# A change to a kernel

A Trainium2 kernel in Tile for eight cores. Each change is traced through the code before it is run; then its result is given, and at the end why.

## The inputs

From the reference program:

~~~python
D_MODEL = 2048
BATCH = 1
SEQ = 512
DEPTH = 1
RET_HEADS = 8
RET_QK_DIM = 128
RET_V_DIM = 128
RET_QK_WIDTH = RET_HEADS * RET_QK_DIM
RET_WIDTH = RET_HEADS * RET_V_DIM
CONV_WIDTH = D_MODEL // 2
CONV_GROUPS = 8
CONV_K = 3
CHUNK = 128
N_BRANCH = 2
ROPE_BASE = 10000.0
EPS = 1e-6
COL_SIZES = (RET_QK_WIDTH, RET_QK_WIDTH, RET_WIDTH, RET_WIDTH,
             CONV_WIDTH, CONV_WIDTH, CONV_WIDTH, CONV_WIDTH,
             N_BRANCH * D_MODEL)
COL_SPLITS = tuple(int(c) for c in np.cumsum(COL_SIZES)[:-1])
IN_COLS = int(sum(COL_SIZES))
BRANCH_WIDTH = RET_WIDTH
kernel_name = "hybrid_retention_shortconv_gated_block"
_drawn_inputs = setup_float32
def setup_float32(seed: int = 0) -> dict:
    key = jax.random.key(0)
    ks = jax.random.split(key, 12)
    f32 = jnp.float32
    x = jax.random.normal(ks[0], (BATCH, SEQ, D_MODEL), f32)
    norm_gain = 1.0 + 0.02 * jax.random.normal(ks[1], (DEPTH, D_MODEL), f32)
    w_in = jax.random.normal(ks[2], (DEPTH, D_MODEL, IN_COLS), f32) * D_MODEL ** -0.5
    base_logit = jnp.log(2.0 ** (5.0 + jnp.arange(RET_HEADS, dtype=f32)) - 1.0)
    decay_logit_fwd = base_logit[None] + 0.1 * jax.random.normal(ks[3], (DEPTH, RET_HEADS), f32)
    decay_logit_bwd = base_logit[None] + 0.1 * jax.random.normal(ks[4], (DEPTH, RET_HEADS), f32)
    ret_gn_gain = 1.0 + 0.02 * jax.random.normal(ks[5], (DEPTH, RET_WIDTH), f32)
    conv_w = jax.random.normal(ks[6], (DEPTH, CONV_K, CONV_WIDTH), f32) * CONV_K ** -0.5
    w_branch = jax.random.normal(ks[7], (DEPTH, N_BRANCH, BRANCH_WIDTH, D_MODEL), f32) * BRANCH_WIDTH ** -0.5
    w_out = jax.random.normal(ks[8], (DEPTH, D_MODEL, D_MODEL), f32) * D_MODEL ** -0.5
    final_gain = 1.0 + 0.02 * jax.random.normal(ks[9], (D_MODEL,), f32)
    return {"x": x, "norm_gain": norm_gain, "w_in": w_in,
            "decay_logit_fwd": decay_logit_fwd, "decay_logit_bwd": decay_logit_bwd,
            "ret_gn_gain": ret_gn_gain, "conv_w": conv_w, "w_branch": w_branch,
            "w_out": w_out, "final_gain": final_gain}
def setup_float32(seed=0):
    import zlib
    import numpy as np
    out = dict(_drawn_inputs(seed))
    spreads = {}
    factors = {'norm_gain': 3.16, 'ret_gn_gain': 8.0, 'final_gain': 2.784}
    for name, (base, spread) in spreads.items():
        noise = np.random.default_rng([zlib.crc32(name.encode()), seed]).standard_normal(out[name].shape)
        drawn = base * np.exp(spread * noise) if base else spread * noise
        out[name] = __import__('jax').numpy.asarray(drawn.astype(out[name].dtype))
    for name, factor in factors.items():
        out[name] = (out[name] * factor).astype(out[name].dtype)
    return out
def setup_inputs():
    return {k: jnp.asarray(v).astype(jnp.bfloat16) for k, v in setup_float32(0).items()}
~~~

## The kernel

This version passes the check below.

~~~python
import numpy as np
from concourse import bass, mybir
from concourse.libnrt import PhysicalAddress
from concourse.masks import make_identity
from concourse.replica_groups import get_dma_mask_from_physical, logical_to_physical_core_id
F32 = mybir.dt.float32
BF16 = mybir.dt.bfloat16
ACT = mybir.ActivationFunctionType
OP = mybir.AluOpType
AX = mybir.AxisListType
ENG = mybir.EngineType
S = 512
D = 2048
NK = 16
EPS = 1e-6
SET_LN_EXP = "natural_log_exp_and_others"
SET_TANH = "exp_and_others"
LOCAL = [0, 1, 8, 9, 2, 10]
SHARED = [3, 4, 5, 6, 7, 11, 12, 13, 14, 15]
KORDER = LOCAL + SHARED
TA = 384
TB = S - TA
def input_shard_spec():
    return {}
def _rope_tables():
    pos = np.arange(S, dtype=np.float32)
    inv = (np.float32(10000.0) ** (-np.arange(0, 128, 2, dtype=np.float32) / 128)).astype(np.float32)
    ang = inv[:, None] * pos[None, :]
    cos, sin = np.cos(ang), np.sin(ang)
    return (
        np.concatenate([cos, cos], 0).astype(np.float32),
        np.concatenate([-sin, sin], 0).astype(np.float32),
    )
def kernel(tc, ins, outs):
    nc = tc.nc
    out = outs[0]
    pid = nc.partition_id()
    groups = [list(range(8))]
    x, w_in = ins["x"], ins["w_in"]
    cos_np, sin_np = _rope_tables()
    cos_d = nc.inline_tensor(cos_np, name="rope_cos")
    sin_d = nc.inline_tensor(sin_np, name="rope_sin")
    mm = nc.tensor.matmul
    act = nc.scalar.activation
    tt = nc.vector.tensor_tensor
    ts = nc.vector.tensor_scalar
    stt = nc.vector.scalar_tensor_tensor
    with (
        tc.sbuf_pool(name="big", bufs=1) as big,
        tc.sbuf_pool(name="wk", bufs=1) as wk,
        tc.psum_pool(name="ps", bufs=1) as ps,
    ):
        xs = [big.tile([128, 4, 256], BF16, name=f"xs{i}") for i in range(3)]
        rows = big.tile([128, 1024], BF16, name="rows")
        hL = {k: big.tile([128, S], BF16, name=f"hL{k}") for k in LOCAL}
        hs_own = big.tile([128, 10, 64], BF16, name="hs_own")
        hs_all = big.tile([128, 8, 10, 64], BF16, name="hs_all")
        rb_own = big.tile([128, 64], F32, name="rb_own")
        rb_all = big.tile([128, 8, 64], F32, name="rb_all")
        wA = [big.tile([128, 6, 128], BF16, name=f"wA{k}") for k in range(NK)]
        wB = [big.tile([128, 4, 2, 128], BF16, name=f"wB{k}") for k in range(4)]
        wm = [big.tile([128, 4, 2, 256], BF16, name=f"wm{k}", tag=f"wm{k}") for k in range(4)]
        wbr = [big.tile([128, 8, 256], BF16, name=f"wbr{i}") for i in range(2)]
        wo = big.tile([128, NK, 256], BF16, name="wo")
        br_all = [big.tile([128, 8, S], BF16, name=f"br_all{i}") for i in range(2)]
        mg_all = [big.tile([128, 8, 2, n], BF16, name=f"mg_all{i}") for i, n in enumerate((TA, TB))]
        fin_all = [big.tile([128, 8, 136], F32, name=f"fin_all{i}") for i in range(4)]
        xc = big.tile([128, 4, 256], BF16, name="xc")
        rb = rb_all[:].rearrange("p r t -> p (r t)")
        def b16(nm, n=S, tag=None):
            return wk.tile([128, n], BF16, name=nm, tag=tag or nm)
        def f32(nm, n=S, tag=None):
            return wk.tile([128, n], F32, name=nm, tag=tag or nm)
        bank_n = [0]
        def bank(i, dt=F32, n=S):
            bank_n[0] += 1
            return ps.tile([128, n], dt, name=f"b{i}_{bank_n[0]}", tag=f"b{i}")
        ident = b16("ident", 128)
        make_identity(nc, ident[:])
        for t in range(4):
            (nc.gpsimd if t == 3 else nc.vector).memset(fin_all[t][:], 0.0)
        shared = [rb_all, hs_all, *br_all, *mg_all, *fin_all]
        with (
            tc.collective(replica_groups=groups, shared_outs=[t[:] for t in shared], sems=10) as cc,
            tc.manual_schedule(engines={ENG.PE, ENG.Activation, ENG.DVE, ENG.Pool, ENG.SP}),
        ):
            def bcast(i, dst, src, pattern):
                inc = cc.remote_dma_broadcast_einops(dst[:], src[:], remote_sem=cc.sems[i], repeat=pattern)
                cc.wait_inc(cc.sems[i], inc, acquire=[dst[:]])
            def send_to_rank0(i, dst, src):
                for arm in tc.SwitchCoreId([ENG.Pool], n=128):
                    rank = arm.logical % 8
                    to = logical_to_physical_core_id(arm.logical - rank, arm.node_id_4)
                    pa = PhysicalAddress.from_phys(to)
                    mask = get_dma_mask_from_physical(arm.pa.phys, to)
                    use = sum(1 << e for e in [e for e in range(16) if mask >> e & 1][:8])
                    cc.remote_dma(
                        dst[:, rank, :],
                        src[:],
                        remote_sem=cc.sems[i],
                        pid=pa.pnc,
                        routing_id=pa.rid,
                        dma_engine_mask=use,
                    )
                    if rank == 0:
                        cc.wait_inc(cc.sems[i], 64, acquire=[dst[:]])
            gsm = wk.tile([16, 128], BF16, name="gsm")
            csm = wk.tile([4, 128], BF16, name="csm")
            def load_strip(i, c0, eng):
                eng.dma_start(out=xs[i][:], in_=x[0, :, c0 : c0 + 256].rearrange("(b p) d -> p b d", p=128))
            def load_wA(k, eng):
                r = w_in[0, k * 128 : (k + 1) * 128, 0:8192].rearrange("p (j c) -> p j c", j=8)
                eng.dma_start(out=wA[k][:], in_=r[:, 0:6, bass.ds(pid * 128, 128)])
            def load_wB(q, eng):
                r = w_in[0, q * 512 : (q + 1) * 512, 0:8192].rearrange("(k p) (j c) -> p k j c", p=128, j=8)
                for g in range(2):
                    eng.dma_start(out=wB[q][:, :, g, :], in_=r[:, :, 6 + g, bass.ds(pid * 128, 128)])
            load_strip(0, 0, nc.sync)
            nc.scalar.dma_start(out=gsm[:], in_=ins["norm_gain"][0, :].rearrange("(k p) -> k p", p=128))
            load_strip(1, 1024, nc.sync)
            load_wA(0, nc.scalar)
            for h in range(2):
                nc.scalar.dma_start(
                    out=rows[h * 64 : (h + 1) * 64, :], in_=x[0, bass.ds(pid * 64, 64), h * 1024 : (h + 1) * 1024]
                )
            load_wA(1, nc.sync)
            load_wA(8, nc.sync)
            for h in range(2):
                nc.sync.dma_start(
                    out=xs[2][:, :, h * 128 : (h + 1) * 128],
                    in_=x[0, :, h * 1024 + 256 : h * 1024 + 384].rearrange("(b p) d -> p b d", p=128),
                )
            for k in (9, 2, 10):
                load_wA(k, nc.sync)
            lgt = wk.tile([128, 2], BF16, name="lgt")
            for i, nm in enumerate(("decay_logit_fwd", "decay_logit_bwd")):
                nc.gpsimd.dma_start(out=lgt[:, i : i + 1], in_=ins[nm][0:1, bass.ds(pid, 1)].broadcast_to([128, 1]))
            nc.gpsimd.dma_start(out=csm[0:3, :], in_=ins["conv_w"][0, :, bass.ds(pid * 128, 128)])
            nc.gpsimd.dma_start(out=csm[3:4, :], in_=ins["ret_gn_gain"][:, bass.ds(pid * 128, 128)])
            onesf = f32("onesf", 128)
            nc.gpsimd.memset(onesf[:], 1.0)
            ones = b16("ones", 128)
            nc.gpsimd.memset(ones[:], 1.0)
            eps = f32("eps", 1)
            nc.gpsimd.memset(eps[:], EPS)
            ub = b16("ub", S + 2)
            nc.gpsimd.memset(ub[:, 0:1], 0.0)
            nc.gpsimd.memset(ub[:, S + 1 : S + 2], 0.0)
            diff = f32("diff", 896)
            nc.gpsimd.iota(diff[:], [[1, 896]], base=-384, channel_multiplier=-1, allow_small_or_imprecise_dtypes=True)
            nc.scalar.preload_act_table_set(SET_LN_EXP)
            i2 = f32("i2", 64)
            tt(i2[:], ident[:, 0:64], ident[:, 64:128], OP.add)
            perm = b16("perm", 128)
            nc.vector.tensor_copy(perm[:, 0:64], ident[:, 64:128])
            nc.vector.tensor_copy(perm[:, 64:128], ident[:, 0:64])
            accA = [bank(2 + i) for i in range(6)]
            gT = f32("gT", 16)
            cT = f32("cT", 4)
            def rhs_of(k, r0=0, r1=8):
                if k in hL:
                    return hL[k][:, r0 * 64 : r1 * 64]
                return hs_all[:, r0:r1, SHARED.index(k), :]
            def as_out(ap, k):
                return ap if k in hL else ap.rearrange("p (r t) -> p r t", t=64)
            def step_a(k):
                for i in range(6):
                    mm(
                        as_out(accA[i][:], k),
                        wA[k][:, i, :],
                        rhs_of(k),
                        start=k == KORDER[0],
                        stop=k == KORDER[-1],
                    )
            tpn = [0]
            def transp(k):
                si, off = {0: (0, 0), 1: (0, 128), 8: (1, 0), 9: (1, 128), 2: (2, 0), 10: (2, 128)}[k]
                tp = bank(tpn[0] % 2, BF16)
                tpn[0] += 1
                for b in range(4):
                    nc.tensor.transpose(tp[:, b * 128 : (b + 1) * 128], xs[si][:, b, off : off + 128], ident[:])
                ts(hL[k][:], tp[:], gT[:, k : k + 1], None, OP.mult)
            pt = bank(0, BF16, 16)
            nc.tensor.transpose(pt[:], gsm[:], ident[0:16, 0:16])
            tpn[0] += 1
            nc.vector.tensor_copy(gT[:], pt[:])
            transp(0)
            transp(1)
            step_a(0)
            sp = bank(tpn[0] % 2, BF16, 640)
            tpn[0] += 1
            for i in range(5):
                nc.tensor.transpose(sp[:, i * 128 : (i + 1) * 128], rows[:, (3 + i) * 128 : (4 + i) * 128], ident[:])
            spv = sp[:].rearrange("p (i h t) -> p i h t", i=5, h=2)
            for h in range(2):
                tt(
                    hs_own[:, h * 5 : (h + 1) * 5, :],
                    spv[:, :, h, :],
                    gT[:, h * 8 + 3 : h * 8 + 8].unsqueeze(2).broadcast_to([128, 5, 64]),
                    OP.mult,
                )
            bcast(0, hs_all, hs_own, "R p k t -> S p R k t")
            nc.gpsimd.memset(wA[3][0:1, 0, 0:2], 0.0)
            sqj = b16("sqj", 1024)
            ssq = f32("ssq", 1)
            act(sqj[:], rows[:], ACT.Square, accum_out=ssq[:])
            ssd = f32("ssd", 64)
            ts(ssd[:], i2[:], ssq[:], None, OP.mult)
            step_a(1)
            sb = bank(tpn[0] % 2, F32, 64)
            tpn[0] += 1
            mm(sb[:], onesf[:], ssd[:], start=True, stop=True)
            rbl = f32("rbl", 64)
            act(rbl[:], sb[:], ACT.Ln, scale=1.0 / D, bias=eps[:])
            act(rb_own[:], rbl[:], ACT.Exp, scale=-0.5)
            bcast(1, rb_all, rb_own, "R p t -> S p R t")
            transp(8)
            transp(9)
            step_a(8)
            transp(2)
            step_a(9)
            transp(10)
            step_a(2)
            step_a(10)
            pt2 = bank(tpn[0] % 2, BF16, 4)
            nc.tensor.transpose(pt2[:], csm[:], ident[0:4, 0:4])
            ts(cT[:], pt2[:], 0.5, None, OP.mult)
            cos, sin = f32("cos"), f32("sin")
            fgain = b16("fgain", 256)
            for k in SHARED[:6]:
                load_wA(k, nc.sync)
            nc.sync.dma_start(out=cos[:], in_=cos_d[:, :])
            nc.sync.dma_start(out=sin[:], in_=sin_d[:, :])
            for k in SHARED[6:]:
                load_wA(k, nc.sync)
            for q in range(4):
                load_wB(q, nc.sync)
            for q in range(4):
                r = w_in[0, q * 512 : (q + 1) * 512, 8192:12288].rearrange("(k p) (b d) -> p k b d", p=128, b=2)
                for b in range(2):
                    nc.sync.dma_start(out=wm[q][:, :, b, :], in_=r[:, :, b, bass.ds(pid * 256, 256)])
            for b in (1, 0):
                nc.sync.dma_start(
                    out=wbr[b][:],
                    in_=ins["w_branch"][0, b].rearrange("(k p) d -> p k d", p=128)[:, :, bass.ds(pid * 256, 256)],
                )
            nc.sync.dma_start(
                out=wo[:], in_=ins["w_out"][0].rearrange("(k p) d -> p k d", p=128)[:, :, bass.ds(pid * 256, 256)]
            )
            nc.sync.dma_start(
                out=xc[:], in_=x[0].rearrange("(b p) d -> p b d", p=128)[:, :, bass.ds(pid * 256, 256)]
            )
            nc.sync.dma_start(
                out=fgain[:], in_=ins["final_gain"][bass.ds(pid * 256, 256)].unsqueeze(0).broadcast_to([128, 256])
            )
            lgf = f32("lgf", 2)
            t_a = f32("t_a", 2)
            act(t_a[:], lgt[:], ACT.Abs)
            act(t_a[:], t_a[:], ACT.Exp, scale=-1.0)
            act(t_a[:], t_a[:], ACT.Ln, bias=1.0)
            ts(lgf[:], lgt[:], 0.0, None, OP.min)
            tt(lgf[:], lgf[:], t_a[:], OP.subtract)
            nlgb = f32("nlgb", 1)
            ts(nlgb[:], lgf[:, 1:2], -1.0, None, OP.mult)
            dec = f32("dec", 896)
            ts(dec[:], diff[:], 0.0, lgf[:, 0:1], OP.max, OP.mult)
            ts(diff[:], diff[:], 0.0, nlgb[:], OP.min, OP.mult)
            tt(dec[:], dec[:], diff[:], OP.add)
            act(dec[:], dec[:], ACT.Exp)
            ts(dec[:], dec[:], 128.0 ** -0.5, None, OP.mult)
            nc.scalar.preload_act_table_set(SET_TANH)
            rb2 = f32("rb2")
            tt(rb2[:], rb, rb, OP.mult)
            tt(cos[:], cos[:], rb, OP.mult)
            tt(sin[:], sin[:], rb, OP.mult)
            for k in SHARED:
                step_a(k)
            aq, ak, av, agr, acb, acc_c = accA
            qa, ka, tq, tk, vT = b16("qa"), b16("ka"), b16("tq"), b16("tk"), b16("vT")
            ccn, cbn, gcn, grn = b16("ccn"), b16("cbn"), b16("gcn"), b16("grn")
            act(ka[:], ak[:], ACT.Copy)
            tt(tk[:], ak[:], cos[:], OP.mult)
            act(qa[:], aq[:], ACT.Copy)
            tt(tq[:], aq[:], cos[:], OP.mult)
            tt(vT[:], av[:], rb, OP.mult)
            tt(grn[:], agr[:], rb, OP.mult)
            tgr = f32("tgr", tag="diff")
            act(tgr[:], grn[:], ACT.Tanh, scale=0.5)
            def step_b(acc, g, k0, k1):
                for n in range(k0, k1):
                    k = KORDER[n]
                    mm(as_out(acc[:], k), wB[k // 4][:, k % 4, g, :], rhs_of(k), start=n == 0, stop=n == NK - 1)
            acx = bank(0)
            step_b(acx, 0, 0, 9)
            rk = bank(1)
            mm(rk[:], perm[:], ka[:], start=True, stop=True)
            rq = bank(3)
            mm(rq[:], perm[:], qa[:], start=True, stop=True)
            kr, qr = b16("kr"), b16("qr")
            tt(kr[:], rk[:], sin[:], OP.mult)
            tt(kr[:], kr[:], tk[:], OP.add)
            tt(qr[:], rq[:], sin[:], OP.mult)
            tt(qr[:], qr[:], tq[:], OP.add)
            tt(ccn[:], acc_c[:], rb2[:], OP.mult)
            step_b(acx, 0, 9, NK)
            vp = bank(2, BF16)
            for b in range(4):
                nc.tensor.transpose(vp[:, b * 128 : (b + 1) * 128], vT[:, b * 128 : (b + 1) * 128], ident[:])
            vt = b16("vt")
            act(vt[:], vp[:], ACT.Copy)
            ats = []
            for jb in range(4):
                sc = bank([4, 1, 3, 2][jb])
                mm(sc[:], kr[:, jb * 128 : (jb + 1) * 128], qr[:], start=True, stop=True)
                at = b16(f"at{jb}", tag=["qa", "ka", "tq", "tk"][jb])
                tt(at[:], sc[:], dec[:, 384 - 128 * jb : 896 - 128 * jb], OP.mult)
                ats.append(at)
            gconv = bank(5)
            step_b(gconv, 1, 0, 9)
            ob = bank(4)
            for jb in range(4):
                mm(ob[:], vt[:, jb * 128 : (jb + 1) * 128], ats[jb][:], start=jb == 0, stop=jb == 3)
            step_b(gconv, 1, 9, NK)
            ms = bank(0)
            tt(ub[:, 1 : S + 1], acx[:], ccn[:], OP.mult)
            cv = f32("cv")
            act(cv[:], ub[:, 0:S], ACT.Copy, scale=cT[:, 0:1])
            stt(grn[:], tgr[:], 1.0, grn[:], OP.add, OP.mult)
            ts(grn[:], grn[:], cT[:, 3:4], None, OP.mult)
            osq = b16("osq")
            act(osq[:], ob[:], ACT.Square)
            og, bret = b16("og"), b16("bret")
            tt(og[:], ob[:], grn[:], OP.mult)
            stt(cv[:], ub[:, 1 : S + 1], cT[:, 1:2], cv[:], OP.mult, OP.add)
            stt(cv[:], ub[:, 2 : S + 2], cT[:, 2:3], cv[:], OP.mult, OP.add)
            tt(cbn[:], acb[:], rb, OP.mult)
            tt(cbn[:], cbn[:], cv[:], OP.mult)
            tgc = f32("tgc", tag="cv")
            tt(gcn[:], gconv[:], rb, OP.mult)
            act(tgc[:], gcn[:], ACT.Tanh, scale=0.5)
            nc.scalar.preload_act_table_set(SET_LN_EXP)
            mm(ms[:], ones[:], osq[:], start=True, stop=True)
            orr = f32("orr", tag="diff")
            act(orr[:], ms[:], ACT.Ln, scale=1.0 / 128, bias=eps[:])
            act(orr[:], orr[:], ACT.Exp, scale=-0.5)
            nc.scalar.preload_act_table_set(SET_TANH)
            stt(gcn[:], tgc[:], 1.0, gcn[:], OP.add, OP.mult)
            bconv = b16("bconv")
            tt(bconv[:], cbn[:], gcn[:], OP.mult)
            bcast(2, br_all[1], bconv, "R p f -> S p R f")
            tt(bret[:], og[:], orr[:], OP.mult)
            bcast(3, br_all[0], bret, "R p f -> S p R f")
            RNG = [(0, 6), (6, 8)]
            gates = {}
            def gate(h, dt, br, bk):
                r0, r1 = RNG[h]
                n = (r1 - r0) * 64
                acc = bank(bk, F32, n)
                for i, k in enumerate(KORDER):
                    mm(
                        as_out(acc[:], k),
                        wm[k // 4][:, k % 4, br, dt * 128 : (dt + 1) * 128],
                        rhs_of(k, r0, r1),
                        start=i == 0,
                        stop=i == NK - 1,
                    )
                gn = wk.tile([128, n], BF16, name=f"gn{h}{dt}{br}", tag=f"gn{h}")
                tt(gn[:], acc[:], rb[:, r0 * 64 : r1 * 64], OP.mult)
                gs = wk.tile([128, n], F32, name=f"gs{h}{dt}{br}")
                act(gs[:], gn[:], ACT.Tanh, scale=0.5)
                gates[h, dt, br] = gs
            def up(h, bks):
                r0, r1 = RNG[h]
                n = (r1 - r0) * 64
                mg = wk.tile([128, 2, n], BF16, name=f"mg{h}")
                us = {}
                for i, (br, dt) in enumerate([(1, 0), (1, 1), (0, 0), (0, 1)]):
                    acc = bank(bks[i], F32, n)
                    for k in range(8):
                        mm(
                            acc[:],
                            wbr[br][:, k, dt * 128 : (dt + 1) * 128],
                            br_all[br][:, k, r0 * 64 : r1 * 64],
                            start=k == 0,
                            stop=k == 7,
                        )
                    u = wk.tile([128, n], BF16, name=f"u{h}{br}{dt}")
                    stt(u[:], gates[h, dt, br][:], 1.0, acc[:], OP.add, OP.mult)
                    us[br, dt] = u
                    if br == 0:
                        tt(mg[:, dt, :], us[0, dt][:], us[1, dt][:], OP.add)
                bcast(4 + h, mg_all[h], mg, "R p t f -> S p R t f")
            def fin(t, bk):
                h, tl = (0, t) if t < 3 else (1, 0)
                acc = bank(bk, F32, 256)
                for k in range(NK):
                    mm(
                        acc[:],
                        mg_all[h][:, k // 2, k % 2, tl * 128 : (tl + 1) * 128],
                        wo[:, k, :],
                        start=k == 0,
                        stop=k == NK - 1,
                    )
                y = f32(f"y{t}", 256, tag=f"y{t % 2}")
                stt(y[:], acc[:], 0.5, xc[:, t, :], OP.mult, OP.add)
                pay = f32(f"pay{t}", 136)
                nc.gpsimd.memset(pay[:, 128:136], 0.0)
                sqy = b16(f"sqy{t}", 256)
                act(sqy[:], y[:], ACT.Square, accum_out=pay[:, 128:129])
                tt(pay[:, 0:128].bitcast(BF16), y[:], fgain[:], OP.mult)
                send_to_rank0(6 + t, fin_all[t], pay)
            def store(t):
                ot = big.tile([128, 8, 256], BF16, name=f"ot{t}", tag=f"wm{t}")
                st = f32(f"st{t}", 1)
                nc.vector.tensor_reduce(
                    st[:], fin_all[t][:, :, 128:129].rearrange("p r o -> p (r o)"), axis=AX.X, op=OP.add
                )
                act(st[:], st[:], ACT.Ln, scale=1.0 / D, bias=eps[:])
                act(st[:], st[:], ACT.Exp, scale=-0.5)
                ts(ot[:], fin_all[t][:].bitcast(BF16)[:, :, 0:256], st[:], None, OP.mult)
                nc.sync.dma_start(
                    out=out[0, t * 128 : (t + 1) * 128, :].rearrange("p (r f) -> p r f", r=8), in_=ot[:]
                )
            gate(0, 0, 1, 1)
            gate(0, 1, 1, 2)
            gate(0, 0, 0, 3)
            gate(0, 1, 0, 5)
            up(0, [6, 7, 4, 0])
            gate(1, 0, 1, 0)
            gate(1, 1, 1, 1)
            gate(1, 0, 0, 2)
            gate(1, 1, 0, 3)
            nc.scalar.preload_act_table_set(SET_LN_EXP)
            up(1, [4, 5, 6, 7])
            fin(0, 0)
            fin(1, 1)
            fin(2, 2)
            store(0)
            fin(3, 3)
            store(1)
            store(2)
            store(3)
~~~

## The check

Each version is built for the chip and then run in the instruction-level simulator with its race detector on. The run must end, and the outputs must be finite and agree with the reference within bounds. A version can fail by a data race, a semaphore race, a deadlock, NaN or inf, wrong values, a read of memory that it has not written, or a refusal by the build. The simulator fills memory that was never written with NaN and refuses most reads of bytes that still belong to an earlier tile. Tile gives a tile its slot at its first write; tiles of one tag take their slots in the order in which the code first writes them, while other ready work may be reordered; a deadlock over slots is found when the kernel is built. The race detector takes semaphore waits and drains, with what follows from them, as order. Queue order serves between TensorE's matmuls and transposes, except in the row-tile case below; on another engine it does not order a compute instruction's write after an earlier compute instruction's read, whatever the distance. It also counts as data races, when nothing orders them, two engines on one PSUM bank and 32-partition quadrant, reads included; two matmuls from different row tiles of one tiling mode into one bank and quadrant; and two Pool instructions in which different Q7 cores both read or both write the same 16 partitions, the cores being counted from each operand's start partition. A wait on an engine's compute instruction covers its earlier compute instructions. Most reads of SBUF or PSUM bytes last written under another tensor's name are refused, padding included.

## Change 1, to the kernel above

~~~diff
--- before.py
+++ after.py
@@ -15,8 +15,9 @@
 EPS = 1e-6
 SET_LN_EXP = "natural_log_exp_and_others"
 SET_TANH = "exp_and_others"
-LOCAL = [0, 1, 8, 9, 2, 10]
-SHARED = [3, 4, 5, 6, 7, 11, 12, 13, 14, 15]
+LOCAL = [0, 1, 2, 3, 4, 5]
+SHARED = [6, 7, 8, 11, 12, 13, 9, 10, 14, 15]
+NS1 = 6
 KORDER = LOCAL + SHARED
 TA = 384
 TB = S - TA
@@ -53,8 +54,8 @@
         xs = [big.tile([128, 4, 256], BF16, name=f"xs{i}") for i in range(3)]
         rows = big.tile([128, 1024], BF16, name="rows")
         hL = {k: big.tile([128, S], BF16, name=f"hL{k}") for k in LOCAL}
-        hs_own = big.tile([128, 10, 64], BF16, name="hs_own")
-        hs_all = big.tile([128, 8, 10, 64], BF16, name="hs_all")
+        hs_own = [big.tile([128, n, 64], BF16, name=f"hs_own{n}") for n in (NS1, 10 - NS1)]
+        hs_all = [big.tile([128, 8, n, 64], BF16, name=f"hs_all{n}") for n in (NS1, 10 - NS1)]
         rb_own = big.tile([128, 64], F32, name="rb_own")
         rb_all = big.tile([128, 8, 64], F32, name="rb_all")
         wA = [big.tile([128, 6, 128], BF16, name=f"wA{k}") for k in range(NK)]
@@ -77,19 +78,23 @@
             return ps.tile([128, n], dt, name=f"b{i}_{bank_n[0]}", tag=f"b{i}")
         ident = b16("ident", 128)
         make_identity(nc, ident[:])
-        for t in range(4):
-            (nc.gpsimd if t == 3 else nc.vector).memset(fin_all[t][:], 0.0)
-        shared = [rb_all, hs_all, *br_all, *mg_all, *fin_all]
+        warm = b16("warm")
+        nc.vector.memset(warm[:], 0.0)
+        shared = [rb_all, *hs_all, *br_all, *mg_all, *fin_all]
         with (
-            tc.collective(replica_groups=groups, shared_outs=[t[:] for t in shared], sems=10) as cc,
+            tc.collective(replica_groups=groups, shared_outs=[t[:] for t in shared], sems=11) as cc,
             tc.manual_schedule(engines={ENG.PE, ENG.Activation, ENG.DVE, ENG.Pool, ENG.SP}),
         ):
             def bcast(i, dst, src, pattern):
                 inc = cc.remote_dma_broadcast_einops(dst[:], src[:], remote_sem=cc.sems[i], repeat=pattern)
                 cc.wait_inc(cc.sems[i], inc, acquire=[dst[:]])
             def send_to_rank0(i, dst, src):
+                nc.vector.tensor_copy(dst[:, 0, :], src[:])
                 for arm in tc.SwitchCoreId([ENG.Pool], n=128):
                     rank = arm.logical % 8
+                    if rank == 0:
+                        cc.wait_inc(cc.sems[i], 56, acquire=[dst[:, 1:8, :]])
+                        continue
                     to = logical_to_physical_core_id(arm.logical - rank, arm.node_id_4)
                     pa = PhysicalAddress.from_phys(to)
                     mask = get_dma_mask_from_physical(arm.pa.phys, to)
@@ -102,8 +107,6 @@
                         routing_id=pa.rid,
                         dma_engine_mask=use,
                     )
-                    if rank == 0:
-                        cc.wait_inc(cc.sems[i], 64, acquire=[dst[:]])
             gsm = wk.tile([16, 128], BF16, name="gsm")
             csm = wk.tile([4, 128], BF16, name="csm")
             def load_strip(i, c0, eng):
@@ -116,22 +119,24 @@
                 for g in range(2):
                     eng.dma_start(out=wB[q][:, :, g, :], in_=r[:, :, 6 + g, bass.ds(pid * 128, 128)])
             load_strip(0, 0, nc.sync)
-            nc.scalar.dma_start(out=gsm[:], in_=ins["norm_gain"][0, :].rearrange("(k p) -> k p", p=128))
-            load_strip(1, 1024, nc.sync)
+            nc.sync.dma_start(out=gsm[:], in_=ins["norm_gain"][0, :].rearrange("(k p) -> k p", p=128))
             load_wA(0, nc.scalar)
+            own = x[0, bass.ds(pid * 64, 64), :]
             for h in range(2):
                 nc.scalar.dma_start(
-                    out=rows[h * 64 : (h + 1) * 64, :], in_=x[0, bass.ds(pid * 64, 64), h * 1024 : (h + 1) * 1024]
+                    out=rows[h * 64 : (h + 1) * 64, 384:1024], in_=own[:, 768 + h * 640 : 768 + (h + 1) * 640]
                 )
             load_wA(1, nc.sync)
-            load_wA(8, nc.sync)
+            load_strip(1, 256, nc.sync)
+            load_wA(2, nc.sync)
+            load_wA(3, nc.sync)
+            load_strip(2, 512, nc.sync)
             for h in range(2):
-                nc.sync.dma_start(
-                    out=xs[2][:, :, h * 128 : (h + 1) * 128],
-                    in_=x[0, :, h * 1024 + 256 : h * 1024 + 384].rearrange("(b p) d -> p b d", p=128),
+                nc.scalar.dma_start(
+                    out=rows[h * 64 : (h + 1) * 64, 0:384], in_=own[:, h * 384 : (h + 1) * 384]
                 )
-            for k in (9, 2, 10):
-                load_wA(k, nc.sync)
+            load_wA(4, nc.sync)
+            load_wA(5, nc.sync)
             lgt = wk.tile([128, 2], BF16, name="lgt")
             for i, nm in enumerate(("decay_logit_fwd", "decay_logit_bwd")):
                 nc.gpsimd.dma_start(out=lgt[:, i : i + 1], in_=ins[nm][0:1, bass.ds(pid, 1)].broadcast_to([128, 1]))
@@ -151,6 +156,8 @@
             nc.scalar.preload_act_table_set(SET_LN_EXP)
             i2 = f32("i2", 64)
             tt(i2[:], ident[:, 0:64], ident[:, 64:128], OP.add)
+            ident2 = b16("ident2", 128)
+            ts(ident2[:], ident[:], 2.0, None, OP.mult)
             perm = b16("perm", 128)
             nc.vector.tensor_copy(perm[:, 0:64], ident[:, 64:128])
             nc.vector.tensor_copy(perm[:, 64:128], ident[:, 0:64])
@@ -160,7 +167,8 @@
             def rhs_of(k, r0=0, r1=8):
                 if k in hL:
                     return hL[k][:, r0 * 64 : r1 * 64]
-                return hs_all[:, r0:r1, SHARED.index(k), :]
+                n = SHARED.index(k)
+                return hs_all[0][:, r0:r1, n, :] if n < NS1 else hs_all[1][:, r0:r1, n - NS1, :]
             def as_out(ap, k):
                 return ap if k in hL else ap.rearrange("p (r t) -> p r t", t=64)
             def step_a(k):
@@ -174,39 +182,48 @@
                     )
             tpn = [0]
             def transp(k):
-                si, off = {0: (0, 0), 1: (0, 128), 8: (1, 0), 9: (1, 128), 2: (2, 0), 10: (2, 128)}[k]
+                si, off = k // 2, (k % 2) * 128
                 tp = bank(tpn[0] % 2, BF16)
                 tpn[0] += 1
                 for b in range(4):
                     nc.tensor.transpose(tp[:, b * 128 : (b + 1) * 128], xs[si][:, b, off : off + 128], ident[:])
                 ts(hL[k][:], tp[:], gT[:, k : k + 1], None, OP.mult)
+            def warm_up(n):
+                for _ in range(n):
+                    mm(accA[5][:], warm[:, 0:128], warm[:], start=True, stop=True)
+            warm_up(6)
             pt = bank(0, BF16, 16)
             nc.tensor.transpose(pt[:], gsm[:], ident[0:16, 0:16])
             tpn[0] += 1
             nc.vector.tensor_copy(gT[:], pt[:])
             transp(0)
             transp(1)
+            warm_up(2)
             step_a(0)
             sp = bank(tpn[0] % 2, BF16, 640)
             tpn[0] += 1
             for i in range(5):
                 nc.tensor.transpose(sp[:, i * 128 : (i + 1) * 128], rows[:, (3 + i) * 128 : (4 + i) * 128], ident[:])
             spv = sp[:].rearrange("p (i h t) -> p i h t", i=5, h=2)
-            for h in range(2):
-                tt(
-                    hs_own[:, h * 5 : (h + 1) * 5, :],
-                    spv[:, :, h, :],
-                    gT[:, h * 8 + 3 : h * 8 + 8].unsqueeze(2).broadcast_to([128, 5, 64]),
-                    OP.mult,
-                )
-            bcast(0, hs_all, hs_own, "R p k t -> S p R k t")
-            nc.gpsimd.memset(wA[3][0:1, 0, 0:2], 0.0)
+            for p0, pn, part in ((0, 3, 0), (3, 2, 1)):
+                for h in range(2):
+                    tt(
+                        hs_own[part][:, h * pn : (h + 1) * pn, :],
+                        spv[:, p0 : p0 + pn, h, :],
+                        gT[:, 6 + h * 5 + p0 : 6 + h * 5 + p0 + pn].unsqueeze(2).broadcast_to([128, pn, 64]),
+                        OP.mult,
+                    )
+                bcast((0, 10)[part], hs_all[part], hs_own[part], "R p k t -> S p R k t")
+            nc.gpsimd.memset(wA[6][0:1, 0, 0:2], 0.0)
             sqj = b16("sqj", 1024)
             ssq = f32("ssq", 1)
             act(sqj[:], rows[:], ACT.Square, accum_out=ssq[:])
+            transp(2)
+            transp(3)
+            step_a(1)
             ssd = f32("ssd", 64)
             ts(ssd[:], i2[:], ssq[:], None, OP.mult)
-            step_a(1)
+            step_a(2)
             sb = bank(tpn[0] % 2, F32, 64)
             tpn[0] += 1
             mm(sb[:], onesf[:], ssd[:], start=True, stop=True)
@@ -214,17 +231,15 @@
             act(rbl[:], sb[:], ACT.Ln, scale=1.0 / D, bias=eps[:])
             act(rb_own[:], rbl[:], ACT.Exp, scale=-0.5)
             bcast(1, rb_all, rb_own, "R p t -> S p R t")
-            transp(8)
-            transp(9)
-            step_a(8)
-            transp(2)
-            step_a(9)
-            transp(10)
-            step_a(2)
-            step_a(10)
+            transp(4)
+            transp(5)
+            for k in (3, 4, 5):
+                step_a(k)
             pt2 = bank(tpn[0] % 2, BF16, 4)
             nc.tensor.transpose(pt2[:], csm[:], ident[0:4, 0:4])
             ts(cT[:], pt2[:], 0.5, None, OP.mult)
+            for t in range(4):
+                nc.gpsimd.memset(fin_all[t][:], 0.0)
             cos, sin = f32("cos"), f32("sin")
             fgain = b16("fgain", 256)
             for k in SHARED[:6]:
@@ -393,21 +408,20 @@
             def fin(t, bk):
                 h, tl = (0, t) if t < 3 else (1, 0)
                 acc = bank(bk, F32, 256)
+                mm(acc[:], ident2[:], xc[:, t, :], start=True, stop=False)
                 for k in range(NK):
                     mm(
                         acc[:],
                         mg_all[h][:, k // 2, k % 2, tl * 128 : (tl + 1) * 128],
                         wo[:, k, :],
-                        start=k == 0,
+                        start=False,
                         stop=k == NK - 1,
                     )
-                y = f32(f"y{t}", 256, tag=f"y{t % 2}")
-                stt(y[:], acc[:], 0.5, xc[:, t, :], OP.mult, OP.add)
                 pay = f32(f"pay{t}", 136)
                 nc.gpsimd.memset(pay[:, 128:136], 0.0)
                 sqy = b16(f"sqy{t}", 256)
-                act(sqy[:], y[:], ACT.Square, accum_out=pay[:, 128:129])
-                tt(pay[:, 0:128].bitcast(BF16), y[:], fgain[:], OP.mult)
+                act(sqy[:], acc[:], ACT.Square, scale=0.5, accum_out=pay[:, 128:129])
+                stt(pay[:, 0:128].bitcast(BF16), acc[:], 0.5, fgain[:], OP.mult, OP.mult)
                 send_to_rank0(6 + t, fin_all[t], pay)
             def store(t):
                 ot = big.tile([128, 8, 256], BF16, name=f"ot{t}", tag=f"wm{t}")
@@ -417,26 +431,30 @@
                 )
                 act(st[:], st[:], ACT.Ln, scale=1.0 / D, bias=eps[:])
                 act(st[:], st[:], ACT.Exp, scale=-0.5)
-                ts(ot[:], fin_all[t][:].bitcast(BF16)[:, :, 0:256], st[:], None, OP.mult)
-                nc.sync.dma_start(
-                    out=out[0, t * 128 : (t + 1) * 128, :].rearrange("p (r f) -> p r f", r=8), in_=ot[:]
-                )
+                v = fin_all[t][:].bitcast(BF16)[:, :, 0:256]
+                o = out[0, t * 128 : (t + 1) * 128, :].rearrange("p (r f) -> p r f", r=8)
+                ts(ot[:, 0:5, :], v[:, 0:5, :], st[:], None, OP.mult)
+                act(ot[:, 5:8, :], v[:, 5:8, :], ACT.Copy, scale=st[:])
+                for arm in tc.SwitchCoreId([ENG.SP], n=128):
+                    if arm.logical % 8 == 0:
+                        nc.sync.dma_start(out=o[:, 5:8, :], in_=ot[:, 5:8, :])
+                        nc.sync.dma_start(out=o[:, 0:5, :], in_=ot[:, 0:5, :])
             gate(0, 0, 1, 1)
             gate(0, 1, 1, 2)
             gate(0, 0, 0, 3)
             gate(0, 1, 0, 5)
             up(0, [6, 7, 4, 0])
-            gate(1, 0, 1, 0)
-            gate(1, 1, 1, 1)
-            gate(1, 0, 0, 2)
-            gate(1, 1, 0, 3)
+            gate(1, 0, 1, 1)
+            gate(1, 1, 1, 2)
+            gate(1, 0, 0, 3)
+            gate(1, 1, 0, 5)
             nc.scalar.preload_act_table_set(SET_LN_EXP)
-            up(1, [4, 5, 6, 7])
-            fin(0, 0)
-            fin(1, 1)
-            fin(2, 2)
+            up(1, [6, 7, 4, 0])
+            fin(0, 1)
+            fin(1, 2)
             store(0)
-            fin(3, 3)
+            fin(2, 3)
             store(1)
+            fin(3, 5)
             store(2)
             store(3)
~~~

### Trace

1. Hunks in order.
 - `LOCAL` becomes k 0 to 5. `SHARED` becomes `[6,7,8,11,12,13,9,10,14,15]`, with `NS1 = 6`.
 - `hs_own` and `hs_all` become lists of a 6-slice tile and a 4-slice tile.
 - The `fin_all` memsets move from before the collective to after `pt2`, all on Pool. `warm` is new. `sems` goes from 10 to 11.
 - `send_to_rank0` gains a local DVE copy into slot 0. Rank 0 no longer sends and waits for 56 on `dst[:, 1:8, :]`.
 - Loads of `gsm`, `rows`, `xs` and `wA` are rearranged. `ident2` is new.
 - `transp` indexing changes, `warm_up` writes `accA[5]` (bank 7), and a second broadcast uses `cc.sems[10]`.
 - `fin` adds x through PE, drops `y`, and reads `acc` from ACT and DVE. `store` splits its scaling over DVE and ACT, and only rank 0 stores. Banks and the order of the tail change.

2. Do the shared slices match their indices? `rows[..., 384:1024]` takes columns 768+640h to 768+640(h+1). At h=0 these are k 6 to 10, at h=1 k 11 to 15. Transpose i reads `rows[:, (3+i)*128 : ...]`, so `spv[:, i, h, :]` is k = 6+5h+i.
 - Part 0 (p0=0, pn=3) writes 6,7,8 then 11,12,13, with gain columns 6..8 and 11..13.
 - Part 1 (p0=3, pn=2) writes 9,10 then 14,15, with gain columns 9,10 and 14,15.
 
 `SHARED.index(9)` is 6, which gives `hs_all[1]` slot 0, and k=15 gives slot 3. All agree. Columns 0:384 take x columns 384h to 384(h+1), so the two halves cover k 0 to 5. Each token's 2048 squares are counted once before `i2` folds the halves.

3. Local slices: `si, off = k // 2, (k % 2) * 128`, and the strips start at 0, 256 and 512. k=0 is strip 0 offset 0, k=3 is strip 1 offset 128, k=5 is strip 2 offset 128. `wA` 0 to 5 are loaded before use, and 6 to 15 by the two `SHARED` loops. `step_a` runs 0,1,2,3,4,5 and then `SHARED`. Start falls on k=0 and stop on k=15, so each k is added once. The memset on `wA[6]` is overwritten by the first shared load, and Tile orders that pair.

4. PSUM rotation of the head: `pt` bank 0, `transp(0)` 1, `transp(1)` 0, `sp` 1, `transp(2)` 0, `transp(3)` 1, `sb` 0, `transp(4)` 1, `transp(5)` 0, `pt2` 1. Each earlier tile's reader on DVE or ACT is traced before the next write to its bank. `sp` needs 1280 bytes of a 2 KiB bank. `warm_up` writes zeros into `accA[5]`. `step_a(0)` then starts there with `start=True`, and the Trainium skill's PSUM page says such a matmul overwrites. TensorE completes in order, so no old sum survives.

5. Can the two broadcasts lock? Each core fills both `hs_own` parts from `sp`, with no remote input. Broadcast 0 needs only part 0, and every core reaches it. Broadcast 10 follows on its own semaphore. Indices 0 to 10 fit `sems=11`, and no index is used by two transfers. The long Pool wait delays the shared weight loads, none of which feeds a broadcast. No cycle forms.

6. Are the moved memsets ordered before remote writes into rank 0's `fin_all`? The memsets stand on Pool after `bcast(1)` and before `bcast(2)`. Rank 0's PE in `up(0)` reads `br_all`, acquired by a later wait, so PE's wait covers those earlier Pool memsets if the acquire sits on Pool. Its use inside arms for `[ENG.Pool]` indicates that. The chain continues PE to DVE `u`, DVE `mg`, `bcast(4)`. A peer's `fin(0)` needs rank 0's part of `mg_all[0]`, and its send needs `pay`. So each remote write follows the memset through semaphores, not merely through Pool issue order.

7. The gather counts: eight engines are chosen per send, which fits the old 64 for eight senders. Seven senders now give 56. Rank 0's own slot comes from `tensor_copy(dst[:, 0, :], src[:])`, ordered after the Pool memset, the ACT accumulation and the DVE write to `pay`. Peers write slots 1 to 7, bytes disjoint from slot 0. The fp32 copy carries packed bf16 pairs. Finite bf16 upper halves make finite fp32 words, and an fp32-to-fp32 copy keeps their low halves. On other ranks the copy fills only their own slot 0, and the rest stays zero, so their later reads are of written bytes.

8. Does the residual keep its value? `ident2` is exactly 2, so `acc` starts at 2x and gains the projection. Half of it is x + 0.5·projection, as `y` was. `start=True` comes once, on the full 256 columns, then `start=False` sixteen times. Square with `scale=0.5` gives y², and `stt(..., acc, 0.5, fgain, mult, mult)` gives y·gain. The `stt` has one PSUM tensor and one SBUF tensor, which is legal. Its bf16 output goes to SBUF.

9. ACT and DVE both read `acc` in one bank, and the PSUM page counts reads against reads as a collision. Both accesses are to the same tile, and Tile serialises a same-bank pair of engines within a tensor. The ACT read therefore completes before the DVE read. This is closed by a dependency, not by luck of timing.

10. Tail banks: gates of h=0 use 1,2,3,5, `up(0)` 6,7,4,0, gates of h=1 1,2,3,5, `up(1)` 6,7,4,0, `fin` 1,2,3,5. Each reuse follows a DVE reader earlier in the code, and none of those readers depends on the new tile. `ot` takes the slot of `wm{t}`, 4096 bytes both, and every gate precedes `store(0)`.

11. `store`: DVE writes groups 0 to 4 and ACT groups 5 to 7, disjoint, and both stores cover all eight. Copy with a per-partition fp32 scale is an ordinary ACTIVATE operand. Rank 0 may wait in `store(0)` before its `fin(2)`, but by then both merge broadcasts are issued and no peer waits on rank 0 again.

12. Only rank 0 now writes `out`. Earlier, other ranks stored scaled zeros, which could not match a reference, so the compared result must be rank 0's. How `SwitchCoreId` balances an arm without a DMA is not printed. That leaves a residual risk, as does any finiteness test on other ranks' outputs.

13. Space: two `y` slots of 1 KiB go. `warm` (1 KiB) and `ident2` (256 bytes) come, and the split tiles total the same. No growth arises.

14. No fault stands. The riskiest new access is the remote write into `fin_all` against the late memset. It is closed by `bcast(4 + h, mg_all[h], mg, ...)`, reached only after PE's acquire of `br_all` on Pool. The forecast is a pass, with the empty switch arms as the main doubt.

Verdict before the run: it passes the check (chance of passing: 82 in 100).

### Result

The version failed with a data race.

~~~text
concourse.bass_interp.WorkerRaceCondition: Worker process crashed during simulation: 1 (exit code 1)
Worker 1 raised bass_rust.RaceCondition: Multi-core race on fin_all0_157: prior op issued by core 0, current op issued by core 1 (detected on core 0)
WRITE(fin_all0_157) without proper synchronization with prior op WRITE(fin_all0_157) which is core 0 Pool instruction #19, but this WRITE is only synchronized with core 0 Pool instructions through #18.
Prior Instruction I-335 :  PL Memset out=[dt.float32@fin_all0_157_set:[[1088, 128], [1, 1088]]] mode=Const constant=0  layer=timed_kernel
Current Instruction I-874 :  PL RemoteDMAHostgenTriggerAnt wait:S[monotonic_255]>=R[Pool_monotonic_255_cnt] out=[dt.float32@fin_all0_157_set+136:[[1088, 128], [1, 136]]] in=[dt.float32@pay0_862_set:[[136, 128], [1, 136]]] local_sem_update=SyncUpdate(sync_type='semaphore', id=112, ant_name='DMAHOSTGEN0_88', update_mode='sem-add-imm', update_value=8, update_reg=None) dma_engine_masks=[255] alu_ops=[0] n_srcs=[1] n_dsts=[1] dst_core_ids=[4] dst_routing_ids=[0] dst_write_sems=[107] dst_write_sem_names=['collective_6_88'] src_core_ids=[256] src_read_sems=[256] src_read_sem_names=['']  layer=timed_k [cut]
Prior Instruction Traceback:
File "kernel.py", line 242, in kernel
nc.gpsimd.memset(fin_all[t][:], 0.0)
Current Instruction Traceback:
File "kernel.py", line 453, in kernel
fin(0, 1)
File "kernel.py", line 425, in fin
send_to_rank0(6 + t, fin_all[t], pay)
File "kernel.py", line 102, in send_to_rank0
cc.remote_dma(
~~~

## Trying a fix

The message sets core 1's Pool send from `fin(0, 1)` into `fin_all0`, slot 1, against core 0's Pool instruction #19, the moved memset. Core 1 knows of core 0's Pool only through #18. Step 6 closed this with an acquire sitting on Pool, but `cc.wait_inc` by default executes nothing there. So PE's later use of `br_all` waits for the remote count, not for Pool's memset. A peer's send follows all of `mg_all[0]`, hence core 0's `mg`, written by DVE, but nothing on that path waits for #19. The moved loop, all on `nc.gpsimd`, set this off for all four tiles. A repair can put the zeroing on the path to a broadcast. On DVE it precedes every `mg` write, so the wait of `bcast(4 + h, ...)` for `mg` covers it, and the late placement stays.

~~~diff
--- before.py
+++ after.py
@@ -240,5 +240,5 @@
             ts(cT[:], pt2[:], 0.5, None, OP.mult)
             for t in range(4):
-                nc.gpsimd.memset(fin_all[t][:], 0.0)
+                nc.vector.memset(fin_all[t][:], 0.0)
             cos, sin = f32("cos"), f32("sin")
             fgain = b16("fgain", 256)
~~~

All four memsets precede both `mg` tiles on DVE. Rank 0's merge broadcast waits for DVE, each peer's `fin` needs that part, and its send needs `pay`, so the order reaches every remote write. Counts, banks and space are unchanged. The slot 0 copy stays on DVE behind its memset. What remains is what the race hid: the count of 56 over unequal arms and the stores made only by rank 0, whose handling on other cores is not printed. Chance of passing: 82 in 100.

The patched version passed the check.

The pass confirms that DVE clears placed before the writes of both `mg` tiles order all four `fin_all` tiles ahead of the peers' sends; on a chip the patched version was not run. It cures the fault with a wait that the program already makes for `mg`. It gives up clearing on Pool beside DVE's head work, and keeps the rest of the change. Clearing before the collective, as the kernel did, is another place, but takes back the delay.

## Why change 1 failed

By the check's rules a wait on an engine's compute instruction covers that engine's earlier compute instructions, while a place in the Pool queue ahead of a trigger orders nothing. Before the change DVE cleared tiles 0 to 2, and tile 3's Pool memset stood ahead of `iota(diff)`, whose DVE consumer waits for Pool beyond it.

On a chip no harm is shown: the memset is queued on Pool ahead of four broadcast triggers, with the whole middle of the kernel between, so only the checker objects.

The trace in hindsight. Step 6 went wrong. It asked the right question, then closed it with "PE's wait covers those earlier Pool memsets if the acquire sits on Pool". Its inference from `SwitchCoreId([ENG.Pool])` was a guess, and "not merely through Pool issue order" was exactly the unproved part. The printed code showed it: no DVE, PE or ACT line from the memsets through `up(1)` touches what they wrote or waits for a newer Pool compute instruction. The patched version makes the step's chain true by starting it on DVE, where `mg` is written.

Step 5's "long Pool wait" is false for the same reason if it means `cc.wait_inc`; what holds the shared loads is the `wA[6]` memset, queued on Pool behind triggers that wait for `hs_own`. Its words that none of those loads feeds a broadcast hold only for broadcasts 0, 10 and 1, since the shared weights feed `bconv` and `bret`. Step 10's claim that each reuse follows a DVE reader is false for bank 0 in `up(0)`, where the last reader of `ms` is ACT; this has no part in the failure. Step 14 repeated the error by naming the right access with the wrong closing line.

To carry over. When a local clear of a buffer that peers write is moved to another engine or later in the code, find a wait on that engine at or after the clear, or a drain of it, that precedes the data the peers wait for; an acquire of some other buffer and a trigger's place in the Pool queue do not supply it to the checker.
